# A change to a kernel

A Trainium2 kernel in raw Bass for eight cores. Each change is traced through the code before it is run; then its result is given, and at the end why.

## The reference

~~~python
import jax, jax.numpy as jnp
from jax import lax
import numpy as np
D_MODEL = 1024
BATCH = 4
SEQ = 4096
DEPTH = 1
CONV_DIM = D_MODEL
CONV_GROUPS = 8
CONV_K = 3
MLSTM_HEADS = 4
MLSTM_DQK = 128
MLSTM_DV = 256
MLSTM_DIM = MLSTM_HEADS * MLSTM_DV
CHUNK = 128
D_FF = 2816
N_MOD = 6
EPS = 1e-6
IN_SIZES = (CONV_DIM, CONV_DIM, CONV_DIM,
            MLSTM_HEADS * MLSTM_DQK, MLSTM_HEADS * MLSTM_DQK,
            MLSTM_DIM, MLSTM_DIM, MLSTM_HEADS, MLSTM_HEADS,
            D_MODEL, D_MODEL)
N_IN = 3 * CONV_DIM + 2 * MLSTM_HEADS * MLSTM_DQK + 2 * MLSTM_DIM + 2 * MLSTM_HEADS + 2 * D_MODEL
F_GATE_OFFSET = 3 * CONV_DIM + 2 * MLSTM_HEADS * MLSTM_DQK + 2 * MLSTM_DIM + MLSTM_HEADS
kernel_name = "hybrid_conv_mlstm_adaln_block"
def _split_points():
    pts, acc = [], 0
    for s in IN_SIZES[:-1]:
        acc += s
        pts.append(acc)
    return tuple(pts)
def rmsnorm(x, g):
    xf = x.astype(jnp.float32)
    y = xf * lax.rsqrt(jnp.mean(xf * xf, axis=-1, keepdims=True) + EPS)
    return (y * g.astype(jnp.float32)).astype(x.dtype)
def causal_dwconv(u, w):
    K = w.shape[0]
    S = u.shape[1]
    up = jnp.pad(u, ((0, 0), (K - 1, 0), (0, 0)))
    y = up[:, 0:S] * w[0]
    for j in range(1, K):
        y = y + up[:, j:j + S] * w[j]
    return y
def mlstm_chunkwise(q, k, v, i_raw, f_raw):
    B, H, S, DK = q.shape
    DV = v.shape[-1]
    L = CHUNK
    NC = S // L
    f32 = jnp.float32
    q = q.astype(f32).reshape(B, H, NC, L, DK) * (DK ** -0.5)
    k = k.astype(f32).reshape(B, H, NC, L, DK)
    v = v.astype(f32).reshape(B, H, NC, L, DV)
    log_i = i_raw.astype(f32).reshape(B, H, NC, L)
    log_f = jax.nn.log_sigmoid(f_raw.astype(f32)).reshape(B, H, NC, L)
    b = jnp.cumsum(log_f, axis=-1)
    g = b[..., -1]
    a = g[..., None] - b + log_i
    m_loc = jnp.max(a, axis=-1)
    w_loc = jnp.exp(a - m_loc[..., None])
    C_loc = jnp.einsum('bhcsk,bhcsv->bhckv', w_loc[..., None] * k, v)
    n_loc = jnp.einsum('bhcs,bhcsk->bhck', w_loc, k)
    def step(carry, xs):
        C, n, m = carry
        g_c, m_c, C_c, n_c = xs
        m_new = jnp.maximum(g_c + m, m_c)
        s_old = jnp.exp(g_c + m - m_new)
        s_new = jnp.exp(m_c - m_new)
        C_next = s_old[..., None, None] * C + s_new[..., None, None] * C_c
        n_next = s_old[..., None] * n + s_new[..., None] * n_c
        return (C_next, n_next, m_new), (C, n, m)
    init = (jnp.zeros((B, H, DK, DV), f32), jnp.zeros((B, H, DK), f32), jnp.zeros((B, H), f32))
    xs = (jnp.moveaxis(g, 2, 0), jnp.moveaxis(m_loc, 2, 0),
          jnp.moveaxis(C_loc, 2, 0), jnp.moveaxis(n_loc, 2, 0))
    _, (C_prev, n_prev, m_prev) = lax.scan(step, init, xs)
    C_prev = jnp.moveaxis(C_prev, 0, 2)
    n_prev = jnp.moveaxis(n_prev, 0, 2)
    m_prev = jnp.moveaxis(m_prev, 0, 2)
    tri = jnp.tril(jnp.ones((L, L), dtype=bool))
    Dlog = b[..., :, None] - b[..., None, :] + log_i[..., None, :]
    Dlog = jnp.where(tri, Dlog, -jnp.inf)
    inter = b + m_prev[..., None]
    m_t = jnp.maximum(inter, jnp.max(Dlog, axis=-1))
    wts = jnp.exp(Dlog - m_t[..., None]) * jnp.einsum('bhctk,bhcsk->bhcts', q, k)
    s_inter = jnp.exp(inter - m_t)
    num = jnp.einsum('bhcts,bhcsv->bhctv', wts, v) \
        + s_inter[..., None] * jnp.einsum('bhctk,bhckv->bhctv', q, C_prev)
    den = jnp.sum(wts, axis=-1) + s_inter * jnp.einsum('bhctk,bhck->bhct', q, n_prev)
    h = num / jnp.maximum(jnp.abs(den), jnp.exp(-m_t))[..., None]
    return h.reshape(B, H, S, DV)
def mixer(h, w_in, b_in, conv_mix_w, mlstm_head_g, w_proj_conv, w_proj_mlstm, w_out):
    B, S, _ = h.shape
    proj = h @ w_in + b_in
    xin, bg, cg, q, k, v, o, ig, fg, gate_c, gate_m = jnp.split(proj, _split_points(), axis=-1)
    y_conv = bg * causal_dwconv(cg * xin, conv_mix_w)
    p_conv = y_conv @ w_proj_conv
    H = MLSTM_HEADS
    to_heads = lambda t, d: t.reshape(B, S, H, d).transpose(0, 2, 1, 3)
    hm = mlstm_chunkwise(to_heads(q, MLSTM_DQK), to_heads(k, MLSTM_DQK), to_heads(v, MLSTM_DV),
                         ig.transpose(0, 2, 1), fg.transpose(0, 2, 1))
    hm = hm.transpose(0, 2, 1, 3).astype(h.dtype)
    hm = rmsnorm(hm, mlstm_head_g)
    hm = jax.nn.sigmoid(o).reshape(B, S, H, MLSTM_DV) * hm
    p_mlstm = hm.reshape(B, S, MLSTM_DIM) @ w_proj_mlstm
    z = jax.nn.sigmoid(gate_c) * p_conv + jax.nn.sigmoid(gate_m) * p_mlstm
    return z @ w_out
def conv_ffn(h, w_up, conv_ffn_w, w_down):
    up = h @ w_up
    a, gt = jnp.split(up, 2, axis=-1)
    a = causal_dwconv(a, conv_ffn_w)
    return (jax.nn.silu(a) * gt) @ w_down
def setup_inputs(seed: int = 0) -> dict:
    key = jax.random.key(seed)
    ks = jax.random.split(key, 20)
    f32 = jnp.float32
    nrm = lambda k, shape, scale: jax.random.normal(k, shape, f32) * scale
    b_in = nrm(ks[6], (DEPTH, N_IN), 0.01)
    f_bias = jnp.linspace(3.0, 6.0, MLSTM_HEADS, dtype=f32)
    b_in = b_in.at[:, F_GATE_OFFSET:F_GATE_OFFSET + MLSTM_HEADS].add(f_bias)
    return {
        "x": nrm(ks[0], (BATCH, SEQ, D_MODEL), 1.0),
        "c": nrm(ks[1], (BATCH, D_MODEL), 1.0),
        "w_ada": nrm(ks[2], (DEPTH, D_MODEL, N_MOD * D_MODEL), 0.5 * D_MODEL ** -0.5),
        "b_ada": nrm(ks[3], (DEPTH, N_MOD * D_MODEL), 0.01),
        "g_norm_mix": 1.0 + nrm(ks[4], (DEPTH, D_MODEL), 0.05),
        "w_in": nrm(ks[5], (DEPTH, D_MODEL, N_IN), D_MODEL ** -0.5),
        "b_in": b_in,
        "conv_mix_w": nrm(ks[7], (DEPTH, CONV_K, CONV_DIM), CONV_K ** -0.5),
        "mlstm_head_g": 1.0 + nrm(ks[8], (DEPTH, MLSTM_HEADS, MLSTM_DV), 0.05),
        "w_proj_conv": nrm(ks[9], (DEPTH, CONV_DIM, D_MODEL), CONV_DIM ** -0.5),
        "w_proj_mlstm": nrm(ks[10], (DEPTH, MLSTM_DIM, D_MODEL), MLSTM_DIM ** -0.5),
        "w_out": nrm(ks[11], (DEPTH, D_MODEL, D_MODEL), D_MODEL ** -0.5),
        "g_norm_ffn": 1.0 + nrm(ks[12], (DEPTH, D_MODEL), 0.05),
        "w_up": nrm(ks[13], (DEPTH, D_MODEL, 2 * D_FF), D_MODEL ** -0.5),
        "conv_ffn_w": nrm(ks[14], (DEPTH, CONV_K, D_FF), CONV_K ** -0.5),
        "w_down": nrm(ks[15], (DEPTH, D_FF, D_MODEL), D_FF ** -0.5),
        "g_final": 1.0 + nrm(ks[16], (D_MODEL,), 0.05),
    }
def reference(x, c, w_ada, b_ada, g_norm_mix, w_in, b_in, conv_mix_w, mlstm_head_g,
              w_proj_conv, w_proj_mlstm, w_out, g_norm_ffn, w_up, conv_ffn_w, w_down, g_final):
    for l in range(DEPTH):
        mod = jax.nn.silu(c) @ w_ada[l] + b_ada[l]
        sh1, sc1, gt1, sh2, sc2, gt2 = jnp.split(mod[:, None, :], N_MOD, axis=-1)
        h = rmsnorm(x, g_norm_mix[l]) * (1.0 + sc1) + sh1
        x = x + gt1 * mixer(h, w_in[l], b_in[l], conv_mix_w[l], mlstm_head_g[l],
                            w_proj_conv[l], w_proj_mlstm[l], w_out[l])
        h = rmsnorm(x, g_norm_ffn[l]) * (1.0 + sc2) + sh2
        x = x + gt2 * conv_ffn(h, w_up[l], conv_ffn_w[l], w_down[l])
    return rmsnorm(x, g_final)
~~~

## The kernel

This version passes the check below. Parts that the changes do not touch are left out, as marked.

~~~python
import itertools
import numpy as np
import concourse.bass as bass
import concourse.mybir as mybir
from concourse.bass_utils import run_bass_kernel_spmd
from contextlib import ExitStack
F32 = mybir.dt.float32
BF16 = mybir.dt.bfloat16
AF = mybir.ActivationFunctionType
ALU = mybir.AluOpType
AX = mybir.AxisListType
D = 1024
NIN = 8200
DFF = 2816
EPS = 1e-6
O_XIN, O_BG, O_CG, O_Q, O_K, O_V, O_O, O_IG, O_FG, O_GC, O_GM = 0, 1024, 2048, 3072, 3584, 4096, 5120, 6144, 6148, 6152, 7176
NSLOT = 6
NFF = 22
HAL = 4
NPF = 16
PLAST = 124
C0 = 16
NTP = C0 + 1024
PC_B, PC_ADA, PC_GMIX, PC_GFFN, PC_CW, PC_CWF, PC_GH, PC_BG, PC_FLAG, PC_C = 0, 56, 104, 112, 120, 144, 210, 218, 226, 227
NPC = 235
# ... lines 26 to 31 left out
def RL(name, n):
    return [Res(f"{name}{i}") for i in range(n)]
class Sched:
    def __init__(self, nc, es):
        self.nc = nc
        self.engs = {"pe": nc.tensor, "act": nc.scalar, "dve": nc.vector, "pool": nc.gpsimd, "sp": nc.sync}
        self.sem = {k: es.enter_context(nc.semaphore("s_" + k)) for k in self.engs}
# ... lines 39 to 46 left out
        for q in self.dq:
            for i, s in enumerate(self.dq[q]["sems"]):
                self.semobj[(q, i)] = s
    def _deps(self, e, reads, writes, own=False):
# ... lines 51 to 68 left out
    def _wait(self, e, deps):
        eng = self.engs[e]
        seen = self.seen[e]
        for k, v in deps.items():
            if seen.get(k, 0) >= v:
                continue
            eng.wait_ge(self.semobj[k], v)
            seen[k] = v
# ... lines 77 to 84 left out
    def op(self, e, fn, reads=(), writes=(), inc=True, own=False):
        self._wait(e, self._deps(e, reads, writes, own))
        ins = fn(self.engs[e])
        if inc:
            ins.then_inc(self.sem[e], 1)
            self.cnt[e] += 1
            self.pending[e] = False
            ev = (e, self.cnt[e])
        else:
            self.pending[e] = True
            ev = (e, self.cnt[e] + 1)
        self._mark(ev, reads, writes)
        return ins
    def dma(self, q, out, in_, reads=(), writes=(), **kw):
        dq = self.dq[q]
        i = dq["next"]
        dq["next"] = (i + 1) % len(dq["sems"])
        deps = self._deps(q, reads, writes)
        if dq["vals"][i] > 0:
            k = (q, i)
            if deps.get(k, 0) < dq["vals"][i]:
                deps[k] = dq["vals"][i]
        self._wait(q, deps)
        ins = self.engs[q].dma_start(out=out, in_=in_, **kw)
        ins.then_inc(dq["sems"][i], 16)
        dq["vals"][i] += 16
        self._mark(((q, i), dq["vals"][i]), reads, writes)
        return ins
    def reuse(self, news, olds):
        for n in news:
            for o in olds:
                if o.w is not None:
                    k, v = o.w
                    if n.r.get(k, 0) < v:
                        n.r[k] = v
                for k, v in o.r.items():
                    if n.r.get(k, 0) < v:
                        n.r[k] = v
    def barrier(self, engines=("pe", "act", "dve"), queues=("sp",)):
# ... lines 124 to 128 left out
        for e in engines:
            self._wait(e, {k: v for k, v in deps.items() if k != e or e in ("act", "dve")})
# ... lines 131 to 134 left out
def _build(plan, rec):
    nc = bass.Bass("TRN2", target_bir_lowering=False)
    dram = lambda name, shape, kind="ExternalInput": nc.dram_tensor(name, list(shape), F32, kind=kind).ap()
    x_d = dram("xin", [4096, D])
# ... lines 139 to 142 left out
    wg_d = dram("w_gate", [128, 64])
# ... lines 144 to 152 left out
    with ExitStack() as es:
        S = Sched(nc, es)
# ... lines 155 to 161 left out
        pcol = sb("pcol_t", [128, NPC])
        modc = sb("modc", [128, 48])
        G1 = sb("G1", [128, 8])
        G2 = sb("G2", [128, 8])
# ... lines 166 to 168 left out
        wgate = sb("wgate", [128, 8, 8], BF16)
        gt1bc = sb("gt1bc", [128, D], BF16)
        gt2bc = sb("gt2bc", [128, D], BF16)
# ... lines 172 to 178 left out
        wslot = [sb(f"wslot{i}", [128, 8, 512], BF16) for i in range(NSLOT)]
        xt = [sb(f"xt{i}", [128, D]) for i in range(2)]
        xnb = [sb(f"xnb{i}", [128, D], BF16) for i in range(4)]
# ... lines 182 to 188 left out
        psum = es.enter_context(nc.psum_tensor("psum", [128, 8, 512], F32))
# ... lines 190 to 197 left out
        def at(region, o, shape, dt=F32):
            n = 1
            for s_ in shape[1:]:
                n *= s_
            b0 = off[region] + o
            if dt == BF16:
                assert b0 % 4 == 0 and (n * 2) % 4 == 0, (region, o, shape)
                v = flat[0:shape[0], b0 // 4:b0 // 4 + n // 2].bitcast(BF16)
            else:
                v = flat[0:shape[0], b0 // 4:b0 // 4 + n]
            if len(shape) == 3:
                v = v.rearrange("p (a b) -> p a b", b=shape[2])
            elif len(shape) == 4:
                v = v.rearrange("p (a b c) -> p a b c", b=shape[2], c=shape[3])
            return v
        hT = at("A", 0, [128, 8, NTP], BF16)
        sgoT = at("B", 0, [128, 8, NTP], BF16)
        qT = at("C", 0, [128, 4, NTP], BF16)
        kT = at("C", 8320, [128, 4, NTP], BF16)
        zT = at("C", 0, [128, 8, NTP], BF16)
        ktok = at("D", 0, [128, 9, 512], BF16)
# ... lines 219 to 224 stand in the diff
        sgf_t = [at("F", 0, [128, NTP]), at("F", 8336, [128, NTP])]
        Sm = [at("F", 12512 + i * 1024, [128, 4, 128], BF16) for i in range(2)]
        Xs = [at("F", 14560, [128, 4, 257])]
        sg_t = [at("F", i * 2080, [128, NTP], BF16) for i in range(2)]
# ... lines 229 to 234 left out
        xnp = ([at("D", i * 2048, [128, D], BF16) for i in range(13)] + [at("E", i * 2048, [128, D], BF16) for i in range(3)])
        kwp = at("B", 0, [128, 16, 512], BF16)
        hTp = [at("F", i * 8192, [128, 8, 512], BF16) for i in range(2)]
        MT = at("F", 0, [128, 8, 512], BF16)
        nsb = at("F", 16384, [128, 512])
# ... lines 240 to 246 stand in the diff
        r_gt1, r_gt2, r_gfin, r_bv, r_bk, r_sqj, r_mc, r_uh, r_ah, r_y = (
            Res(n) for n in ("gt1", "gt2", "gfin", "bv", "bk", "sqj", "mc", "uh", "ah", "y"))
        r_C32, r_Cb = RL("C32_", 4), RL("Cb_", 4)
        r_stat = RL("stat", 64)
        r_ada1 = Res("ada1")
        state = {"bank": 0, "xt": 0, "xnb": 0, "stat": 0, "slot": 0, "resv": set()}
        def next_bank():
            b = state["bank"]
            while b in state["resv"]:
                b = (b + 1) % 8
            state["bank"] = (b + 1) % 8
            return b
# ... lines 259 to 263 left out
        def stat_col():
            c = state["stat"]
            state["stat"] = (c + 1) % 64
            return stat[:, c:c + 1], r_stat[c]
        def spec_src(spec):
# ... lines 269 to 275 stand in the diff
            _, _, kc, ncol = spec
# ... lines 277 to 283 stand in the diff
                W["issue"] += 1
        def load_w(name, t, kc=8, ncol=512):
            spec = (name, t, kc, ncol)
            if plan is None:
                rec.append(spec)
                i = state["slot"]
                state["slot"] = (i + 1) % NSLOT
                issue_w(i, spec)
                return i
            pump_w()
            k = W["use"]
            assert plan[k] == spec, (k, plan[k], spec)
            assert k in W["slot_of"], f"weight tile {k} {spec} has no slot"
            W["use"] += 1
            return W["slot_of"][k]
        def free_w(*slots):
            if plan is None:
                return
# ... lines 302 to 313 stand in the diff
                                               fill=0.0, base=0, channel_multiplier=1), reads=[r_const], writes=[r_const])
        S.op("pool", lambda e: e.memset(maskf[:], 1.0), writes=[r_const])
        S.op("pool", lambda e: e.affine_select(out=maskf[:], in_=maskf[:], pattern=[[1, 128]], compare_op=ALU.is_ge,
                                               fill=0.0, base=0, channel_multiplier=-1), reads=[r_const], writes=[r_const])
# ... lines 318 to 346 left out
        def ada_bcast(n, dst, r_dst, half):
            si = load_w("ada", n * T)
            row0 = half * 512 + (0 if n < 6 else 1024)
# ... lines 350 to 360 left out
        SH1, SH2 = 0, 24
# ... lines 362 to 371 left out
        def norm_to(src, r_src, dst, r_dst, p=128):
            rs, r_rs = rms_rstd(src, r_src, p)
            S.op("dve", lambda e: e.tensor_scalar(out=dst, in0=src, scalar1=rs, scalar2=None, op0=ALU.mult),
                 reads=list(r_src) + [r_rs], writes=[r_dst])
        def load_x(row0, p=128, after=()):
            i = state["xt"]
            state["xt"] = 1 - i
            S.dma("sp", xt[i][0:p, :], x_d[row0:row0 + p, :], reads=after, writes=[r_xt[i]])
            return i
        def xproc(row0, p=128, after=()):
            i = load_x(row0, p, after)
            j = state["xnb"]
# ... lines 384 to 390 stand in the diff
                c = 0
                for a, r_a, p in tiles:
                    S.op("pe", lambda e: e.matmul(psum[:, b, c:c + p], lhsT=a[0:p, k * 128:(k + 1) * 128], rhs=identb[0:p, 0:p], start=True, stop=True),
                         reads=[r_a, r_const], writes=[r_bank[b]], inc=(c + p == n))
                    c += p
                if k % 2 == 0:
                    S.op("act", lambda e: e.activation(out=dst[:, k, col0:col0 + n], in_=psum[:, b, 0:n], func=AF.Identity,
                                                       bias=modc[:, sh0 + k:sh0 + k + 1], scale=G[:, k:k + 1]),
                         reads=[r_bank[b], r_G, r_mod], writes=[r_dst[k]])
                else:
# ... lines 401 to 406 stand in the diff
        def proj_blocks(si, wcol0, src, reads_of, tbs, evac, ncol=512, after=None):
            wv = slot_view(si, 8, ncol)
            for (t0, n) in tbs:
                b = next_bank()
# ... lines 411 to 517 left out
        def gate_mm(src, r_src, c, cols, p, b):
            for k in range(8):
                S.op("pe", lambda e: e.matmul(psum[0:p, b, c * 8:c * 8 + 8], lhsT=src[:, k, cols:cols + p], rhs=wgate[:, k, :],
                                              start=(k == 0), stop=(k == 7)),
                     reads=[r_src[k], r_wgate], writes=[r_bank[b]], inc=(k == 7))
        def gate_evac(raw, r_raw, b, c0, c1, p):
            S.op("dve", lambda e: e.tensor_tensor(out=raw[0:p, c0:c1, :], in0=psum[0:p, b, c0 * 8:c1 * 8].rearrange("p (c g) -> p c g", g=8),
                                                  in1=pcol[0:p, PC_BG:PC_BG + 8].rearrange("p (o g) -> p o g", o=1).to_broadcast([p, c1 - c0, 8]),
# ... lines 526 to 545 stand in the diff
        state["resv"] = {GBK}
        si_k = load_w("in", IN_K)
        def tgroup(g):
            transp([(xnp[c], r_xnp[c], PLAST if c == NPF - 1 else 128) for c in range(g * 4, g * 4 + 4)], hTp[g % 2], 0, r_hTp[g % 2], G1, r_G1, SH1)
        def kproj(c):
# ... lines 551 to 553 left out
            b = next_bank()
            for k in range(8):
                S.op("pe", lambda e: e.matmul(psum[0:p, b, :], lhsT=src[:, k, o:o + p], rhs=wslot[si_k][:, k, :], start=(k == 0), stop=(k == 7)),
                     reads=[r_src[k], r_wslot[si_k]], writes=[r_bank[b]], inc=(k == 7))
# ... lines 558 to 571 stand in the diff
        def stage_layout(first):
# ... lines 573 to 597 stand in the diff
            for g, cs in enumerate(groups):
                for c in cs:
                    gate_mm(hT, r_h[g], c, chunks[c][0], chunks[c][1], b)
            c0 = 0
# ... lines 602 to 605 left out
        def run_stage(st, r_h, hooks):
            chunks, tbs, groups = LAY[st]
            nch = len(chunks)
            first = st == 0
            gof = {c: g for g, cs in enumerate(groups) for c in cs}
            NT = tbs[-1][0] + tbs[-1][1]
            T0 = tbs[0][0]
            def rd_h(k, t0, n):
                return [r_h[g][k] for g in sorted({gof[c] for c in hit(chunks, t0, n)})]
            def tbi(t0, n):
                return [i for i, (a, m) in enumerate(tbs) if a < t0 + n and t0 < a + m]
            r_q = [[Res(f"q{h}_{i}") for i in range(len(tbs))] for h in range(4)]
            r_k = [[Res(f"k{h}_{i}") for i in range(len(tbs))] for h in range(4)]
            r_ktok, r_v = RL("ktok", nch), RL("vaug", nch)
# ... lines 620 to 627 left out
            def evk(h):
                def f(b, t0, n):
                    S.op("act", lambda e: e.activation(out=kT[:, h, t0:t0 + n], in_=psum[:, b, 0:n], func=AF.Identity,
                                                       bias=pcol[:, PC_B + 28 + h:PC_B + 29 + h]),
                         reads=[r_bank[b], r_pc], writes=[r_k[h][tbi(t0, n)[0]]])
                return f
            def vproj(c, si_v):
                t0, p, _ = chunks[c]
# ... lines 636 to 672 left out
            def at_A(c):
                j = c % 2
                t0, p, _ = chunks[c]
# ... lines 676 to 683 left out
            def at_old(c):
# ... lines 685 to 688 left out
            def at_X(c):
                j = c % 2
                t0, p, _ = chunks[c]
# ... lines 692 to 698 left out
            def at_new(c):
# ... lines 700 to 707 left out
            def at_den(c):
                j = c % 2
                p = chunks[c][1]
                S.op("dve", lambda e: e.scalar_tensor_tensor(out=d4[j][0:p].rearrange("p (h o) -> p h o", o=1), in0=Xs[0][0:p, :, 256:257], scalar=-1.0,
                                                             in1=Xs[0][0:p, :, 256:257], op0=ALU.mult, op1=ALU.max),
                     reads=[r_Xs[0]], writes=[r_d4[j]])
# ... lines 714 to 736 stand in the diff
                j = c % 4
                t0, p, _ = chunks[c]
                for half in range(2):
                    b = next_bank()
# ... lines 741 to 751 left out
            def unit_o(j):
# ... lines 753 to 755 left out
                def ev(b, t0, n):
                    S.op("act", lambda e: e.activation(out=sgf_t[j % 2][:, t0:t0 + n], in_=psum[:, b, 0:n], func=AF.Sigmoid,
                                                       bias=pcol[:, PC_B + 48 + j:PC_B + 49 + j]), reads=[r_bank[b], r_pc], writes=[r_sgf[j % 2]])
# ... lines 759 to 764 left out
            r_yc = RL("yc", 8)
            S.reuse([r_xs, r_u, r_t3], hooks["F"] + r_sgf)
            S.reuse(r_yc, hooks["E"])
            def unit_x(j):
# ... lines 769 to 775 left out
                def after():
# ... lines 777 to 779 left out
            def unit_c(j):
# ... lines 781 to 784 left out
                         reads=[r_bank[b], r_pc, r_xs], writes=[r_u])
                def after():
                    if first:
                        S.op("dve", lambda e: e.tensor_scalar(out=u_t[:, 2 + T0:2 + T0 + HAL], in0=u_t[:, 2 + T0:2 + T0 + HAL],
# ... lines 789 to 795 stand in the diff
                                                                     in1=t3_t[:, T0:NT], op0=ALU.mult, op1=ALU.add), reads=[r_u, r_pc, r_t3], writes=[r_t3])
                    if j % 4 == 3:
                        free_w(cur[("c", j // 4)])
                yield from proj_blocks(cur[("c", j // 4)], (j % 4) * 128, hT, rd_h, tbs, ev, after=after)
            def unit_b(j):
# ... lines 801 to 804 left out
                def after():
# ... lines 806 to 820 left out
            S.reuse([r_bada], hooks["F"])
            units = [unit_x(0), unit_c(0)]
            for j in range(1, 8):
                units += [unit_x(j), unit_b(j - 1)] + ([unit_ada(j + 3)] if first else []) + [unit_c(j)]
# ... lines 825 to 834 stand in the diff
            for pos, _, fn, c in todo:
                while nd < pos:
                    if next(blocks, 0) == 0:
                        break
# ... lines 839 to 841 left out
                pass
            state["resv"] = set()
            r_sg, r_zc = RL("sg", 2), RL("zc", 2)
            S.reuse(r_sg + r_zc, [r_xs, r_u, r_t3] + r_Sm + r_Xs + r_sgf)
# ... lines 846 to 851 stand in the diff
                    si_gc, si_pc = load_w("in", IN_GC + (j // 4) * T), load_w("pc", (j // 4) * T)
                    si_gm, si_pm = load_w("in", IN_GM + (j // 4) * T), load_w("pm", (j // 4) * T)
                wc = (j % 4) * 128
                def ev_g(b, t0, n, col):
# ... lines 856 to 860 left out
                def ev_pm(b, t0, n):
                    S.op("dve", lambda e: e.tensor_tensor(out=sg[:, t0:t0 + n], in0=psum[:, b, 0:n], in1=sg[:, t0:t0 + n], op=ALU.mult),
                         reads=[r_bank[b], r_s], writes=[r_s])
                    S.op("dve", lambda e: e.tensor_tensor(out=zT[:, j, t0:t0 + n], in0=sg[:, t0:t0 + n], in1=zc[:, t0:t0 + n], op=ALU.add),
                         reads=[r_s, r_c], writes=[r_z[j][tbi(t0, n)[0]]])
                proj(si_gc, wc, hT, rd_h, tbs, lambda b, t0, n: ev_g(b, t0, n, 32 + j))
# ... lines 867 to 913 stand in the diff
            r_as, r_tf = RL("as", 2), RL("tf", 2)
            S.reuse(r_act[0:8], r_hm + r_sgo)
            S.reuse(r_act[8:16], [r for rr in r_z for r in rr])
            S.reuse(r_act[16:22] + r_as, r_sg + r_zc + [r_bada] + r_Sm + r_Xs)
            S.reuse(r_tf, r_yc)
            def up_a(j, si, parts):
# ... lines 920 to 932 left out
                cw = PC_CWF + j * 3
# ... lines 934 to 939 left out
            def up_g(j, si, parts):
                t3, r_t = t3f_t[j % 2], r_tf[j % 2]
                def ev(b, t0, n):
# ... lines 943 to 948 stand in the diff
            for j in range(NFF):
                if j % 4 == 0:
                    nc_ = min(4, NFF - j) * 128
# ... lines 952 to 961 stand in the diff
                if j == 1:
                    up_g(0, si_g, tbs)
                    prev = 1
                    continue
                up_a(j, si_a, tbs)
                if j % 4 == 3 or j == NFF - 1:
                    free_w(si_a)
# ... lines 969 to 993 stand in the diff
                    xv = x1v(c)
                    S.op("dve", lambda e: e.tensor_tensor(out=xv[:, i * 512:(i + 1) * 512], in0=psum[:, b, :], in1=xv[:, i * 512:(i + 1) * 512], op=ALU.add),
                         reads=[r_bank[b], r_x1[c]], writes=[r_x1[c]])
                    if i == 1:
                        rs, r_rs = rms_rstd(xv, [r_x1[c]])
                        S.op("dve", lambda e: e.scalar_tensor_tensor(out=xv, in0=xv, scalar=rs, in1=gfinbc[:], op0=ALU.mult, op1=ALU.mult),
# ... lines 1000 to 1008 stand in the diff
        sml = [sb(f"sml{i}", [128, 12]) for i in range(2)]
# ... lines 1010 to 1038 stand in the diff
        tbs0 = LAY[0][1]
        si_q = load_w("in", IN_Q)
        interleave(gates_prefix(NPF), [(lambda h=h: proj(si_q, h * 128, hT, rd_h, tbs0, evq(h))) for h in range(4)])
        free_w(si_q)
# ... lines 1043 to 1095 left out
        _, evq, evk, rd_h, ones_v, vproj = next(gen)
# ... lines 1097 to 1169 left out
    res = run_bass_kernel_spmd(nc, in_maps, core_ids=list(range(8)))
# ... lines 1171 to 1175 left out
~~~

## The check

Each version is built for the chip and then run in the instruction-level simulator with its race detector on. The run must end, and the outputs must be finite and agree with the reference within bounds. A version can fail by a data race, a semaphore race, a deadlock, NaN or inf, wrong values, a read of memory that it has not written, or a refusal by the build. The simulator fills memory that was never written with NaN and refuses most reads of bytes that still belong to an earlier tile.

## Change 1, to the kernel above

~~~diff
--- before.py
+++ after.py
@@ -219,6 +219,7 @@
         vaug = at("D", 9216, [128, 9, 4, 257], BF16)
         ycT = at("E", 0, [128, 8, NTP], BF16)
         x1 = at("D", 0, [128, 8, D])
+        xt += [at("C", i * 4096, [128, D]) for i in range(4)] + [at("A", i * 4096, [128, D]) for i in range(4)]
         xs_t = at("F", 0, [128, NTP])
         u_t = at("F", 4160, [128, NTP + 2])
         t3_t = at("F", 8336, [128, NTP])
@@ -240,7 +241,7 @@
         shn = [at("F", 18432 + i * 2048, [128, 512]) for i in range(2)]
         bkbc = at("E", 3 * 2048, [128, 512], BF16)
         r_wslot = RL("wslot", NSLOT)
-        r_xt = RL("xt", 2)
+        r_xt = RL("xt", 10)
         r_xnb = RL("xnb", 4)
         r_bank = RL("bank", 8)
         r_const, r_pc, r_mod, r_G1, r_G2, r_scol, r_wgate = (Res(n) for n in ("const", "pc", "mod", "G1", "G2", "scol", "wgate"))
@@ -269,7 +270,7 @@
             name, t, kc, ncol = spec
             src = {"ada": wada_d, "in": win_d, "pc": wpc_d, "pm": wpm_d, "out": wout_d, "ua": wua_d, "ug": wug_d, "dn": wdn_d}[name]
             return src[:, t:t + kc * ncol]
-        W = {"issue": 0, "use": 0, "free": list(range(NSLOT)), "slot_of": {}}
+        W = {"issue": 0, "use": 0, "free": list(range(NSLOT)), "slot_of": {}, "limit": 5}
         def slot_view(i, kc, ncol):
             return wslot[i][:].rearrange("p k n -> p (k n)")[:, 0:kc * ncol].rearrange("p (k n) -> p k n", n=ncol)
         def issue_w(i, spec):
@@ -277,7 +278,7 @@
             S.dma("pool", slot_view(i, kc, ncol).rearrange("p k n -> p (k n)"), spec_src(spec), writes=[r_wslot[i]],
                   max_dma_last_dim=8192)
         def pump_w():
-            while W["free"] and W["issue"] < len(plan):
+            while W["free"] and W["issue"] < min(W["limit"], len(plan)):
                 i = W["free"].pop(0)
                 issue_w(i, plan[W["issue"]])
                 W["slot_of"][W["issue"]] = i
@@ -302,12 +303,19 @@
             for i in slots:
                 W["free"].append(i)
             pump_w()
+        def allow_w(limit, res):
+            if plan is None:
+                return
+            k, v = res.w
+            S._wait("pool", {k: v})
+            W["limit"] = limit
+            pump_w()
         T = 4096
         IN_X, IN_B, IN_C, IN_Q, IN_K, IN_V, IN_O, IN_GC, IN_GM = (t * T for t in (0, 2, 4, 6, 7, 8, 10, 12, 14))
         S.dma("sp", pcol[:], pcol_d, writes=[r_pc])
+        S.dma("pool", wgate[:].rearrange("p k n -> p (k n)"), wg_d, writes=[r_wgate])
         if plan is not None:
             pump_w()
-        S.dma("pool", wgate[:].rearrange("p k n -> p (k n)"), wg_d, writes=[r_wgate])
         S.dma("pool", bkbc, brow_d[:, 0:512].partition_broadcast(128), writes=[r_bk])
         S.op("pool", lambda e: e.memset(identf[:], 1.0), writes=[r_const])
         S.op("pool", lambda e: e.affine_select(out=identf[:], in_=identf[:], pattern=[[-1, 128]], compare_op=ALU.is_equal,
@@ -384,7 +392,10 @@
             state["xnb"] = (j + 1) % 4
             norm_to(xt[i][0:p, :], [r_xt[i]], xnb[j][0:p, :], r_xnb[j], p)
             return j
-        def transp(tiles, dst, col0, r_dst, G, r_G, sh0):
+        def transp(*a):
+            for _ in transp_blocks(*a):
+                pass
+        def transp_blocks(tiles, dst, col0, r_dst, G, r_G, sh0):
             n = sum(p for _, _, p in tiles)
             for k in range(8):
                 b = next_bank()
@@ -401,6 +412,8 @@
                     S.op("dve", lambda e: e.tensor_scalar(out=dst[:, k, col0:col0 + n], in0=psum[:, b, 0:n], scalar1=G[:, k:k + 1],
                                                           scalar2=modc[:, sh0 + k:sh0 + k + 1], op0=ALU.mult, op1=ALU.add),
                          reads=[r_bank[b], r_G, r_mod], writes=[r_dst[k]])
+                if k in (3, 7):
+                    yield
         def proj(*a, **kw):
             for _ in proj_blocks(*a, **kw):
                 pass
@@ -526,20 +539,37 @@
                                                   op=ALU.add), reads=[r_bank[b], r_pc], writes=[r_raw])
         r_xnp, r_kwp = RL("xnp", NPF), RL("kwp", NPF)
         r_hTp = [[Res(f"hTp{i}_{k}") for k in range(8)] for i in range(2)]
-        def xprefix(c, after=()):
-            p = PLAST if c == NPF - 1 else 128
-            i = load_x(c * 128, p, after)
-            norm_to(xt[i][0:p, :], [r_xt[i]], xnp[c][0:p, :], r_xnp[c], p)
+        xseq = [(c * 128, PLAST if c == NPF - 1 else 128) for c in range(NPF)] + [(2048 - HAL, HAL)] + [(2048 + i * 128, 128) for i in range(8)]
+        xbuf = [n % 10 for n in range(NPF)] + [n % 6 for n in range(9)]
+        XQ = {"n": 0, "held": {}}
+        def ask_x(upto=len(xseq)):
+            while XQ["n"] < min(upto, len(xseq)) and xbuf[XQ["n"]] not in XQ["held"]:
+                n = XQ["n"]
+                i = xbuf[n]
+                row0, p = xseq[n]
+                S.dma("sp", xt[i][0:p, :], x_d[row0:row0 + p, :], writes=[r_xt[i]])
+                XQ["held"][i] = n
+                XQ["n"] += 1
+        def norm_x(n, dst, r_dst):
+            i = xbuf[n]
+            assert XQ["held"][i] == n
+            p = xseq[n][1]
+            norm_to(xt[i][0:p, :], [r_xt[i]], dst[0:p, :], r_dst, p)
+            del XQ["held"][i]
+            ask_x()
+        def xprefix(c):
+            norm_x(c, xnp[c], r_xnp[c])
         S.dma("pool", bvbc[:], brow_d[:, 512:1536].partition_broadcast(128), writes=[r_bv])
-        for c in range(2):
-            xprefix(c)
+        ask_x(4)
+        if plan is not None:
+            k_, v_ = r_wslot[W["slot_of"][2]].w
+            S._wait("sp", {k_: v_})
         ada_cols(2)
         ada_cols(3)
         ada_cols(0)
-        si_last = W["slot_of"][2] if plan is not None else 2
-        r_gate_x = r_wslot[si_last]
-        for c in range(2, 4):
-            xprefix(c, [r_gate_x])
+        ask_x()
+        for c in range(4):
+            xprefix(c)
         ada_cols(1)
         gain(G1, r_G1, 8, PC_GMIX)
         GBK = 7
@@ -558,14 +588,24 @@
             S.op("dve", lambda e: e.tensor_tensor(out=kwp[0:p, c, :], in0=psum[0:p, b, :], in1=bkbc[0:p, :], op=ALU.add),
                  reads=[r_bank[b], r_bk], writes=[r_kwp[c]])
             gate_mm(src, r_src, c, o, p, GBK)
+        front_tiles = []
+        def front_norm(f):
+            j = state["xnb"]
+            state["xnb"] = (j + 1) % 4
+            norm_x(NPF + f, xnb[j], r_xnb[j])
+            front_tiles.append((xnb[j], r_xnb[j], xseq[NPF + f][1]))
         tgroup(0)
         for g in range(4):
             for i in range(4):
-                if g < 3 and i < 4:
+                if g < 3:
                     xprefix(g * 4 + 4 + i)
+                elif i < 3:
+                    front_norm(i)
                 if g < 3 and i == 3:
                     tgroup(g + 1)
                 kproj(g * 4 + i)
+            if g == 1:
+                allow_w(6, r_xt[xbuf[13]])
         gate_evac(graw, r_graw, GBK, 0, NPF - 1, 128)
         gate_evac(graw, r_graw, GBK, NPF - 1, NPF, PLAST)
         state["resv"] = set()
@@ -573,25 +613,17 @@
             if first:
                 chunks = [(C0 - HAL, HAL, 2048 - HAL)] + [(C0 + i * 128, 128, 2048 + i * 128) for i in range(8)]
                 tbs = [(C0 - HAL, 512), (C0 - HAL + 512, 258), (C0 - HAL + 770, 258)]
-                groups = [[0], [1, 2, 3, 4], [5, 6, 7, 8]]
+                groups = [[0, 1, 2], [3, 4, 5], [6, 7, 8]]
             else:
                 chunks = [(C0 + i * 128, 128, 3072 + i * 128) for i in range(8)]
                 tbs = [(C0, 512), (C0 + 512, 512)]
-                groups = [[0, 1, 2, 3], [4, 5, 6, 7]]
+                groups = [[0, 1, 2], [3, 4, 5], [6, 7]]
             return chunks, tbs, groups
         LAY = [stage_layout(True), stage_layout(False)]
         def new_h(name, groups):
             return [[Res(f"{name}{g}_{k}") for k in range(8)] for g in range(len(groups))]
         def hit(chunks, t0, n):
             return [c for c, (a, p, _) in enumerate(chunks) if a < t0 + n and t0 < a + p]
-        def front(st, r_h, g):
-            chunks, _, groups = LAY[st]
-            tiles = []
-            for c in groups[g]:
-                t0, p, row0 = chunks[c]
-                j = xproc(row0, p)
-                tiles.append((xnb[j], r_xnb[j], p))
-            return lambda: transp(tiles, hT, chunks[groups[g][0]][0], r_h[g], G1, r_G1, SH1)
         def stage_gates(st, r_h):
             chunks, _, groups = LAY[st]
             b = next_bank()
@@ -714,23 +746,24 @@
                 S.op("dve", lambda e: e.tensor_tensor(out=d4[j][0:p], in0=d4[j][0:p], in1=dmin[0:p, c * 4:c * 4 + 4], op=ALU.max),
                      reads=[r_d4[j], r_gout], writes=[r_d4[j]])
                 S.op("dve", lambda e: e.reciprocal(out=d4[j][0:p], in_=d4[j][0:p]), reads=[r_d4[j]], writes=[r_d4[j]])
-            def at_sq(c):
+            def at_sq(c, hh):
                 j = c % 2
                 p = chunks[c][1]
-                for h in range(4):
+                for h in hh:
                     S.op("act", lambda e: e.activation(out=sqj[0:p, h * 256:(h + 1) * 256], in_=Xs[0][0:p, h, 0:256], func=AF.Square,
                                                        scale=d4[j][0:p, h:h + 1], accum_out=s4[j][0:p, h:h + 1]),
                          reads=[r_Xs[0], r_d4[j]], writes=[r_sqj, r_s4[j]])
-                S.op("act", lambda e: e.activation(out=s4[j][0:p], in_=s4[j][0:p], func=AF.Sqrt, scale=1.0 / 256, bias=EPS), reads=[r_s4[j]], writes=[r_s4[j]])
+                if 3 in hh:
+                    S.op("act", lambda e: e.activation(out=s4[j][0:p], in_=s4[j][0:p], func=AF.Sqrt, scale=1.0 / 256, bias=EPS), reads=[r_s4[j]], writes=[r_s4[j]])
             def at_f(c):
                 j = c % 2
                 p = chunks[c][1]
                 S.op("dve", lambda e: e.reciprocal(out=f4[j][0:p], in_=s4[j][0:p]), reads=[r_s4[j]], writes=[r_f4[j]])
                 S.op("dve", lambda e: e.tensor_tensor(out=f4[j][0:p], in0=f4[j][0:p], in1=d4[j][0:p], op=ALU.mult), reads=[r_f4[j], r_d4[j]], writes=[r_f4[j]])
-            def at_hm(c):
+            def at_hm(c, hh):
                 j, jh = c % 2, c % 4
                 p = chunks[c][1]
-                for h in range(4):
+                for h in hh:
                     S.op("act", lambda e: e.activation(out=hm[jh][0:p, h * 256:(h + 1) * 256], in_=Xs[0][0:p, h, 0:256], func=AF.Identity, scale=f4[j][0:p, h:h + 1]),
                          reads=[r_Xs[0], r_f4[j]], writes=[r_hmb[jh]])
             def at_D(c):
@@ -789,7 +822,7 @@
                                                               scalar1=pcol[:, PC_FLAG:PC_FLAG + 1], scalar2=None, op0=ALU.mult), reads=[r_u, r_pc], writes=[r_u])
                     S.op("dve", lambda e: e.tensor_copy(out=uhalo[:, j, :], in_=u_t[:, NT:NT + 2]), reads=[r_u], writes=[r_uh])
                     cw = PC_CW + j * 3
-                    S.op("act", lambda e: e.activation(out=t3_t[:, T0:NT], in_=u_t[:, 2 + T0:NT + 2], func=AF.Identity, scale=pcol[:, cw + 2:cw + 3]),
+                    S.op("dve", lambda e: e.tensor_scalar(out=t3_t[:, T0:NT], in0=u_t[:, 2 + T0:NT + 2], scalar1=pcol[:, cw + 2:cw + 3], scalar2=None, op0=ALU.mult),
                          reads=[r_u, r_pc], writes=[r_t3])
                     for s_ in (1, 0):
                         S.op("dve", lambda e: e.scalar_tensor_tensor(out=t3_t[:, T0:NT], in0=u_t[:, s_ + T0:NT + s_], scalar=pcol[:, cw + s_:cw + s_ + 1],
@@ -825,10 +858,12 @@
             units += ([unit_ada(11)] if first else []) + [unit_b(7)]
             nblk = 24 * len(tbs) + (8 if first else 0)
             blocks = itertools.chain(*units)
-            parts = [(0.0, at_K), (0.0, at_A), (0.3, at_X), (0.4, at_new), (0.4, at_den), (0.5, at_sq), (0.65, at_f), (0.75, at_hm), (1.3, at_D)]
-            per = nblk / (nch + 0.5)
+            lo, hi = (0, 1), (2, 3)
+            parts = [(-0.7, at_K), (-0.7, at_A), (0.2, at_X), (0.3, at_new), (0.3, at_den), (0.45, lambda c: at_sq(c, lo)), (0.55, lambda c: at_sq(c, hi)),
+                     (0.65, at_f), (0.75, lambda c: at_hm(c, lo)), (0.85, lambda c: at_hm(c, hi)), (1.45, at_D)]
+            per = nblk / (nch + 0.6)
             todo = [((c + f) * per, i, fn, c) for c in range(nch) for i, (f, fn) in enumerate(parts)]
-            todo += [((c + 0.6) * per, 99, at_old, c + 1) for c in range(-1, nch - 1)]
+            todo += [((c + 0.5) * per, 99, at_old, c + 1) for c in range(-1, nch - 1)]
             todo.sort(key=lambda t: t[:2])
             state["resv"] = set(range(XB, XB + 4))
             nd = 0
@@ -846,6 +881,20 @@
             r_z = [[Res(f"z{j}_{i}") for i in range(len(tbs))] for j in range(8)]
             for j in range(8):
                 S.reuse(r_z[j], [r for h in range(4) for r in r_q[h] + r_k[h]])
+            si_w = []
+            r_x1 = RL("x1_", nch)
+            def x1v(c):
+                ci = c - 1 if first else c
+                return x1[:, ci, :]
+            def ask_res(lo_, hi_):
+                for c in range(nch):
+                    t0, p, row0 = chunks[c]
+                    ci = c - 1 if first else c
+                    if p == 128 and lo_ <= ci < hi_:
+                        S.reuse([r_x1[c]], (r_ktok + r_v if ci < 7 else []) + (r_yc if ci >= 6 else []))
+                        S.dma("sp", x1[:, ci, :], x_d[row0:row0 + 128, :], writes=[r_x1[c]])
+            xi_halo = load_x(chunks[0][2], chunks[0][1]) if first else None
+            ask_res(0, 6)
             for j in range(8):
                 sg, zc, r_s, r_c = sg_t[j % 2], zc_t[j % 2], r_sg[j % 2], r_zc[j % 2]
                 if j % 4 == 0:
@@ -867,47 +916,57 @@
                 proj(si_pc, wc, ycT, lambda k, t0, n: [r_yc[k]], tbs, ev_pc)
                 if j % 4 == 3:
                     free_w(si_gc, si_pc)
+                if j == 7:
+                    ask_res(6, 8)
                 proj(si_gm, wc, hT, rd_h, tbs, lambda b, t0, n: ev_g(b, t0, n, 40 + j))
+                if j in (6, 7):
+                    i = j - 6
+                    si_w.append(load_w("out", i * T))
+                    S.op("dve", lambda e: e.tensor_tensor(out=wslot[si_w[i]][:], in0=wslot[si_w[i]][:],
+                                                          in1=gt1bc[:, i * 512:(i + 1) * 512].rearrange("p (o n) -> p o n", o=1).to_broadcast([128, 8, 512]),
+                                                          op=ALU.mult), reads=[r_wslot[si_w[i]], r_gt1], writes=[r_wslot[si_w[i]]])
                 proj(si_pm, wc, sgoT, lambda k, t0, n: [r_hm[c] for c in hit(chunks, t0, n)], tbs, ev_pm)
                 if j % 4 == 3:
                     free_w(si_gm, si_pm)
-            si_w = [load_w("out", i * T) for i in range(2)]
-            for i in range(2):
-                S.op("dve", lambda e: e.tensor_tensor(out=wslot[si_w[i]][:], in0=wslot[si_w[i]][:],
-                                                      in1=gt1bc[:, i * 512:(i + 1) * 512].rearrange("p (o n) -> p o n", o=1).to_broadcast([128, 8, 512]),
-                                                      op=ALU.mult), reads=[r_wslot[si_w[i]], r_gt1], writes=[r_wslot[si_w[i]]])
-            r_x1 = RL("x1_", nch)
-            S.reuse(r_x1, r_ktok + r_v + r_yc)
             r_h2 = new_h("h2", groups)
             for g in range(len(groups)):
                 S.reuse(r_h2[g], [r for gg in r_h for r in gg])
-            pend = None
-            def x1v(c):
-                ci = c - 1 if first else c
-                return x1[:, ci, :]
-            for g, cs in enumerate(groups):
-                tiles = []
-                for c in cs:
-                    t0, p, row0 = chunks[c]
-                    xi = load_x(row0, p)
-                    halo = p < 128
-                    dst, r_d = (xt[xi][0:p, :], r_xt[xi]) if halo else (x1v(c), r_x1[c])
-                    for i in range(2):
-                        b = next_bank()
-                        for k in range(8):
-                            S.op("pe", lambda e: e.matmul(psum[0:p, b, :], lhsT=zT[:, k, t0:t0 + p], rhs=wslot[si_w[i]][:, k, :], start=(k == 0), stop=(k == 7)),
-                                 reads=[r_z[k][q_] for q_ in tbi(t0, p)] + [r_wslot[si_w[i]]], writes=[r_bank[b]], inc=(k == 7))
-                        S.op("dve", lambda e: e.tensor_tensor(out=dst[:, i * 512:(i + 1) * 512], in0=psum[0:p, b, :], in1=xt[xi][0:p, i * 512:(i + 1) * 512],
-                                                              op=ALU.add), reads=[r_bank[b], r_xt[xi]], writes=[r_d])
-                    if pend is not None:
-                        pend()
-                        pend = None
-                    jx = state["xnb"]
-                    state["xnb"] = (jx + 1) % 4
-                    norm_to(dst, [r_d], xnb[jx][0:p, :], r_xnb[jx], p)
-                    tiles.append((xnb[jx], r_xnb[jx], p))
-                pend = (lambda tiles=tiles, g=g, cs=cs: transp(tiles, hT, chunks[cs[0]][0], r_h2[g], G2, r_G2, SH2))
-            free_w(*si_w)
+            tiles2 = [[] for _ in groups]
+            def out_chunk(g, c):
+                t0, p, row0 = chunks[c]
+                halo = p < 128
+                dst, r_d = (xt[xi_halo][0:p, :], r_xt[xi_halo]) if halo else (x1v(c), r_x1[c])
+                for i in range(2):
+                    b = next_bank()
+                    for k in range(8):
+                        S.op("pe", lambda e: e.matmul(psum[0:p, b, :], lhsT=zT[:, k, t0:t0 + p], rhs=wslot[si_w[i]][:, k, :], start=(k == 0), stop=(k == 7)),
+                             reads=[r_z[k][q_] for q_ in tbi(t0, p)] + [r_wslot[si_w[i]]], writes=[r_bank[b]], inc=(k == 7))
+                    S.op("dve", lambda e: e.tensor_tensor(out=dst[:, i * 512:(i + 1) * 512], in0=psum[0:p, b, :], in1=dst[:, i * 512:(i + 1) * 512],
+                                                          op=ALU.add), reads=[r_bank[b], r_d], writes=[r_d])
+                    yield
+                jx = state["xnb"]
+                state["xnb"] = (jx + 1) % 4
+                norm_to(dst, [r_d], xnb[jx][0:p, :], r_xnb[jx], p)
+                tiles2[g].append((xnb[jx], r_xnb[jx], p))
+                yield
+            def transp2(g):
+                yield from transp_blocks(tiles2[g], hT, chunks[groups[g][0]][0], r_h2[g], G2, r_G2, SH2)
+            def drain(*gens):
+                gens = list(gens)
+                while gens:
+                    for g_ in list(gens):
+                        try:
+                            next(g_)
+                        except StopIteration:
+                            gens.remove(g_)
+            rest = list(groups[2])
+            for i, c in enumerate(groups[0] + groups[1]):
+                if i == 4:
+                    drain(out_chunk(1, c), transp2(0))
+                else:
+                    drain(out_chunk(0 if i < 3 else 1, c))
+            for i, c in enumerate(rest[:-1]):
+                drain(out_chunk(2, c), *([transp2(1)] if i == 1 else []))
             def rd_h2(k, t0, n):
                 return [r_h2[g][k] for g in sorted({gof[c] for c in hit(chunks, t0, n)})]
             r_act = RL("act", NFF)
@@ -943,6 +1002,16 @@
                     S.op("dve", lambda e: e.tensor_tensor(out=act_t[j][:, t0:t0 + n], in0=psum[:, b, 0:n], in1=t3[:, t0:t0 + n], op=ALU.mult),
                          reads=[r_bank[b], r_t], writes=[r_act[j]])
                 proj(si, (j % 4) * 128, hT, rd_h2, parts, ev, min(4, NFF - j // 4 * 4) * 128)
+            KS = [(0, 8), (8, 8), (16, 6)]
+            si_dn = [[], []]
+            def dn_tile(i):
+                k0, kn = KS[len(si_dn[i])]
+                s_ = load_w("dn", (i * 22 + k0) * 512, kn, 512)
+                si_dn[i].append(s_)
+                wv = slot_view(s_, kn, 512)
+                S.op("dve", lambda e: e.tensor_tensor(out=wv, in0=wv,
+                                                      in1=gt2bc[:, i * 512:(i + 1) * 512].rearrange("p (o n) -> p o n", o=1).to_broadcast([128, kn, 512]),
+                                                      op=ALU.mult), reads=[r_wslot[s_], r_gt2], writes=[r_wslot[s_]])
             head, tail = tbs[:1], tbs[1:]
             gsl = {}
             prev = None
@@ -952,10 +1021,11 @@
                     gsl[j // 4] = (load_w("ua", j * 1024, 8, nc_), load_w("ug", j * 1024, 8, nc_))
                 si_a, si_g = gsl[j // 4]
                 if j == 0:
+                    drain(out_chunk(2, rest[-1]), *([transp2(1)] if len(rest) == 2 else []))
+                    free_w(*si_w)
                     up_a(0, si_a, head)
                     up_a(1, si_a, head)
-                    pend()
-                    pend = None
+                    drain(transp2(2))
                     up_a(0, si_a, tail)
                     up_a(1, si_a, tail)
                     continue
@@ -969,25 +1039,20 @@
                 up_g(j - 1, gsl[(j - 1) // 4][1], tbs)
                 if (j - 1) % 4 == 3:
                     free_w(gsl[(j - 1) // 4][1])
+                if j == NFF - 1:
+                    dn_tile(0)
+            dn_tile(0)
             up_g(NFF - 1, gsl[(NFF - 1) // 4][1], tbs)
+            dn_tile(0)
             free_w(gsl[(NFF - 1) // 4][1])
-            KS = [(0, 8), (8, 8), (16, 6)]
             main = [c for c in range(nch) if chunks[c][1] == 128]
             jobs = hooks.get("during_down", lambda *_: [])([r for gg in r_h2 for r in gg])
             for i in range(2):
-                si_d = []
-                for k0, kn in KS:
-                    s_ = load_w("dn", (i * 22 + k0) * 512, kn, 512)
-                    si_d.append(s_)
-                    wv = slot_view(s_, kn, 512)
-                    S.op("dve", lambda e: e.tensor_tensor(out=wv, in0=wv,
-                                                          in1=gt2bc[:, i * 512:(i + 1) * 512].rearrange("p (o n) -> p o n", o=1).to_broadcast([128, kn, 512]),
-                                                          op=ALU.mult), reads=[r_wslot[s_], r_gt2], writes=[r_wslot[s_]])
                 for c in main:
                     t0 = chunks[c][0]
                     b = next_bank()
                     for jj in range(NFF):
-                        s_ = si_d[jj // 8]
+                        s_ = si_dn[i][jj // 8]
                         wv = slot_view(s_, KS[jj // 8][1], 512)
                         S.op("pe", lambda e: e.matmul(psum[:, b, :], lhsT=act_t[jj][:, t0:t0 + 128], rhs=wv[:, jj % 8, :], start=(jj == 0), stop=(jj == NFF - 1)),
                              reads=[r_act[jj], r_wslot[s_]], writes=[r_bank[b]], inc=(jj == NFF - 1))
@@ -1000,9 +1065,11 @@
                              reads=[r_x1[c], r_rs, r_gfin], writes=[r_x1[c]])
                         orow = chunks[c][2] - 2048
                         S.dma("sp", y_d[orow:orow + 128, :], xv, reads=[r_x1[c]], writes=[r_y])
-                    elif jobs:
+                    elif c in main[2:5]:
+                        dn_tile(1)
+                    if jobs:
                         jobs.pop(0)()
-                free_w(*si_d)
+                free_w(*si_dn[i])
             for jb in jobs:
                 jb()
             hooks["out"] = {"B": r_act[0:8], "C": r_act[8:16], "F": r_act[16:22] + r_as, "D": r_x1 + r_tf, "E": r_x1 + r_tf}
@@ -1010,29 +1077,36 @@
         r_h0 = new_h("h0_", LAY[0][2])
         S.dma("sp", gfinbc[:], gfin_d.partition_broadcast(128), writes=[r_gfin])
         for g in range(3):
-            front(0, r_h0, g)()
+            S.reuse(r_h0[g], r_xt[6:10])
+        for g in range(3):
+            tiles, front_tiles = front_tiles[0:3], front_tiles[3:]
+            if g == 0:
+                front_norm(3)
+            transp(tiles, hT, LAY[0][0][g * 3][0], r_h0[g], G1, r_G1, SH1)
+            for f in range(g * 3 + 4, min(g * 3 + 7, 9)):
+                front_norm(f)
+        allow_w(1 << 30, r_xt[xbuf[NPF + 8]])
         stage_gates(0, r_h0)
         r_pre = r_xnp + r_kwp + [r_bk]
-        hooks0 = {"B": r_kwp, "C": [], "D": r_xnp, "E": r_xnp + [r_bk], "F": [r for i in range(2) for r in r_hTp[i]]}
+        hooks0 = {"B": r_kwp, "C": r_xt[2:6], "D": r_xnp, "E": r_xnp + [r_bk], "F": [r for i in range(2) for r in r_hTp[i]]}
         r_h1 = new_h("h1_", LAY[1][2])
         def during_down(olds):
-            for g in range(2):
+            for g in range(3):
                 S.reuse(r_h1[g], olds)
-            jobs = []
-            for g in range(2):
-                chunks, _, groups = LAY[1]
+            chunks, _, groups = LAY[1]
+            seq, late = [], []
+            for g in range(3):
                 tiles = []
                 for c in groups[g]:
                     def one(c=c, tiles=tiles):
                         t0, p, row0 = chunks[c]
                         j = xproc(row0, p)
                         tiles.append((xnb[j], r_xnb[j], p))
-                    jobs.append(one)
-                def last(g=g, tiles=tiles, prev=jobs.pop()):
-                    prev()
-                    transp(tiles, hT, LAY[1][0][LAY[1][2][g][0]][0], r_h1[g], G1, r_G1, SH1)
-                jobs.append(last)
-            return jobs
+                    seq.append([one] + late)
+                    late = []
+                late = [lambda g=g, tiles=tiles: transp(tiles, hT, chunks[groups[g][0]][0], r_h1[g], G1, r_G1, SH1)]
+            seq.append(late)
+            return [lambda fs=fs: [f_() for f_ in fs] for fs in seq]
         hooks0["during_down"] = during_down
         gen = run_stage(0, r_h0, hooks0)
         _, evq, evk, rd_h, ones_v, vproj = next(gen)
~~~

### Trace

1. Hunks in order.
- `xt` gains four [128,1024] fp32 views in region C (4096 bytes apart) and four in A; `r_xt` grows to 10.
- `W["limit"]` starts at 5, `pump_w` obeys it, `allow_w` raises it after a Pool wait; the `wgate` DMA moves earlier.
- `transp` becomes a generator with two yields.
- Prefix x loads go through `xseq`, `xbuf`, `ask_x`, `norm_x`; `front_norm` replaces `front`.
- Groups become triples.
- `at_sq` and `at_hm` are split in two, and attention positions shift.
- One conv op moves from ACT to DVE.
- Residual DMAs go straight into `x1`; `out` weights load at j=6 and 7.
- The output projection becomes `out_chunk`, interleaved with `transp2` by `drain`.
- `dn_tile` loads down weights early; `during_down` gets nine jobs.

2. Space. A holds `hT`, 8·1040·2 = 16640 bytes, and C holds `zT` of the same size. Four views end at 3·4096+4096 = 16384, so both fit. In the prefix, `kwp` is in B, `xnp` in D and E, `hTp` in F. No printed prefix tensor sits in A or C.

3. Who protects those bytes afterwards? For A, `S.reuse(r_h0[g], r_xt[6:10])` runs before the first front `transp`. For C, `hooks0` carries `"C": r_xt[2:6]`; the line consuming `hooks["C"]` is left out. Stage 1 already needs that key for `r_act[8:16]`, and `hooks0` had the key as `[]`. `next(gen)` runs after the last `front_norm`, so the readers are recorded by then.

4. Ring of x tiles. `ask_x(4)` issues n=0..3 to buffers 0..3. The second `ask_x()` issues 4..9 and stops at 10, since buffer 0 is held. `xprefix(0..3)` release 0..3, and 10..13 go there. `xprefix(4)` and `(5)` send 14 and 15 to 4 and 5; 16 needs buffer 0, held by 10. `xprefix(10)` releases it and 16 follows, then 17 after 11, and 18..21 after 12..15. `front_norm(0..2)` admit 22, 23 and 24 to 0, 1 and 2. Each `XQ["held"][i] == n` holds, the last being n=24 in buffer 2. The DVE read precedes `ask_x` in emission, so each refill carries the write-after-read wait through `r_xt`.

5. Does the weight limit starve a `load_w`? Tiles 0..3 are the four ada tiles (2, 3, 0, 1), tile 4 is `IN_K`; limit 5 covers these, and `slot_of[2]` exists when SP waits on it. `allow_w(6, r_xt[xbuf[13]])` runs after g=1, when buffer 3's last writer is n=13, already issued; it admits `IN_Q` to a free slot. The limit is lifted before `si_q = load_w(...)`. Pool waits only on a DMA already emitted, so no cycle arises.

6. `xnb` has four buffers. Fronts 0..2 take 0,1,2. At g=0 front 3 takes 3, tiles 0..2 are transposed, then 4,5,6 take 0,1,2. At g=1 tiles 3,4,5 (buffers 3,0,1) are transposed, then 7,8 take 3,0. At g=2 tiles 6,7,8 use 2,3,0. Nothing is overwritten unread. `front_tiles` is rebound in the enclosing scope that `front_norm` reads, so appends land in the new list. Widths are 260, 384, 384, each within one bank's 512.

7. Attention order. Could an earlier `at_A(c+1)` spoil chunk c? It writes `Sm[(c+1)%2]` at c+0.3, and the last reader, `at_X(c-1)`, stands at c-0.8. `at_old(c+1)` at c+0.5 still follows `at_new(c)` at c+0.3, and `at_X(c+1)` at c+1.2 follows. `Xs[0]` is overwritten at c+1.2, after the second `at_hm` at c+0.85. `at_K(c+1)` and `at_new(c)` nearly tie, and float rounding may pick the order. The `at_K` body is left out; `ktok` has nine chunk slots with one Res per chunk, so distinct chunks would not share bytes. `at_D(c)` at c+1.45 reads `hm[c%4]`, rewritten only for c+4. The last, nch+0.45, lies below nch+0.6.

8. Split parts. Each head writes its own `s4` column, and the Sqrt runs only when `3 in hh`. `at_f` at 0.65 follows both halves. The moved conv op is a DVE `tensor_scalar` from `u_t` (F 4160..8328) to `t3_t` (from 8336), a [128,1] scalar, all SBUF fp32: legal and disjoint.

9. Residual loads. Tiles ci 0..5 cover D bytes 0..24576, inside `ktok` plus `vaug` (9216+18504 = 27720). All chunk work has been emitted, so `r_ktok + r_v` hold the final readers. Tile 6 ends at 28672 and reuses both lists; tile 7 starts there and reuses `r_yc`. `ask_res(6, 8)` comes after j=7's `proj(si_pc, ...)`, the last `ycT` reader. The exact offset of E is left out, but tile 7 starts past the 27720 bytes of D's printed tensors. The in-place add reads `r_d`, so it waits for the DMA. The halo uses `xt[xi_halo]`, loaded once in stage 0.

10. `drain` and `xnb`. With start s, group 0 uses s..s+2, chunk index 3 uses s+3, and index 4 reuses s. Its rounds are: half 0, transpose k 0..3; half 1, transpose k 4..7; then the norm. The overwrite is emitted after every group 0 read. Index 7 (s+3) pairs with `transp2(1)` in both stages: by `i == 1` in stage 0, by `len(rest) == 2` in stage 1. The head block ends at column 524 (stage 0) or 528 (stage 1), needing groups 0 and 1 only; `transp2(2)` precedes the tail.

11. A hole is sought: `S.reuse(r_act[8:16], r_z ...)` snapshots before `out_chunk(2, rest[-1])` reads `zT`. Can `act_t[8]` overwrite those bytes too soon? The printed writer is DVE in `up_g`, reading a bank the PE fills much later. The Trainium skill's TensorE page states that matmuls start and complete in program order, so the wait on that later matmul's semaphore covers the earlier `zT` reads. Any write in `up_a`'s hidden lines that reads its projection's bank would likewise have to follow its projection. The hole closes through the data chain.

12. Slots. At j=6 four gate tiles plus `out` 0 make five. At j=7 gc and pc are freed, and `out` 1 fits. At j=21 one `ug` plus three `dn` tiles make four. After `ug` is freed, three `dn_tile(1)` calls on `main[2:5]` bring six of six. `si_dn[1]` has three entries before i=1. `gt1bc` and `gt2bc` come from ada units before these uses.

13. `during_down`: each fourth tile is normalised just before its group's transpose, so four `xnb` buffers are live and none is lost. Nine jobs meet sixteen pops. `r_h1` reuses all `r_h2` after every up projection is emitted.

14. Weighing: no fault was found. The riskiest access is the early writing of `zT`'s bytes by `act_t`, closed by the PE's in-order completion before `up_g`'s `reads=[r_bank[b], r_t]`. What remains is the hidden `at_K` body and the consumer of `hooks["C"]`. The forecast is a pass.

Verdict before the run: it passes the check (chance of passing: 83 in 100).

### Result

The version passed the check. It also gave the right result on a Trainium2 chip.

## Why change 1 passed

A near version gave wrong values:

~~~text
output 0 (4, 4096, 1024): relative error 1.348e-01 (under 2e-2 is asked for); farthest at (2, 360, 728): -0.3325522243976593 for 4.412951946258545
~~~

From that version to this one:

~~~diff
--- before.py
+++ after.py
@@ -944,6 +944,5 @@
                     S.op("dve", lambda e: e.tensor_tensor(out=dst[:, i * 512:(i + 1) * 512], in0=psum[0:p, b, :], in1=dst[:, i * 512:(i + 1) * 512],
                                                           op=ALU.add), reads=[r_bank[b], r_d], writes=[r_d])
-                    if i == 0:
-                        yield
+                    yield
                 jx = state["xnb"]
                 state["xnb"] = (jx + 1) % 4
@@ -967,6 +966,6 @@
                 else:
                     drain(out_chunk(0 if i < 3 else 1, c))
-            while len(rest) > 1:
-                drain(out_chunk(2, rest.pop(0)))
+            for i, c in enumerate(rest[:-1]):
+                drain(out_chunk(2, c), *([transp2(1)] if i == 1 else []))
             def rd_h2(k, t0, n):
                 return [r_h2[g][k] for g in sorted({gof[c] for c in hit(chunks, t0, n)})]
@@ -1023,5 +1022,5 @@
                 si_a, si_g = gsl[j // 4]
                 if j == 0:
-                    drain(out_chunk(2, rest.pop(0)), transp2(1))
+                    drain(out_chunk(2, rest[-1]), *([transp2(1)] if len(rest) == 2 else []))
                     free_w(*si_w)
                     up_a(0, si_a, head)
~~~

`xnb` has four buffers and the groups are triples (stage 1's last is a pair), so within one output pass chunk index 4 reuses the buffer of index 0, and index 7 that of index 3. `drain` advances `out_chunk` first, then `transp2`. With `yield` after both halves, the rounds emit half 0 and k 0..3, then half 1 and k 4..7; only the third round runs `norm_to`. The reused buffer is therefore written after its last transpose read. `if i == 1` (stage 0) and `len(rest) == 2` (stage 1) pair `transp2(1)` with index 7.

The near version yielded only after half 0, so half 1 and `norm_to` preceded k 4..7: index 0's buffer already held index 4. In stage 0 it also normalised index 7 before `transp2(1)` began, so index 3's tile was lost for all k. The semaphores follow emission order, so the result is finite wrong values with no race.

The message's farthest point, sequence 360, likely lies in that tile: 360 = 2·128 + 104, the third main chunk, index 3 of stage 0, if a core takes 2048 consecutive rows (that mapping is left out). The deciding rule comes from the code: readers must be emitted before their buffer is rewritten.

The trace in hindsight. Step 10 decided it: it walked the `drain` rounds and both pairings of index 7 correctly. Step 1, "`transp` becomes a generator": the generator is `transp_blocks`; `transp` still exhausts it. Step 13, "just before its group's transpose": the tiles are 3 and 6, each the first of the next group, normalised just before the previous group's transpose; the buffer conclusion stands. Step 14 ranks the `zT` bytes as riskiest, although the near version failed on `xnb`. Steps 3, 5, 7, 9 and 12 lean on left-out lines: the use of `hooks["C"]`, `ada_cols`, `at_K`, the offset of E, the ada units. The pass in the simulator and the right result on the chip settle step 14's two doubts for these runs.

To carry over. When generators that share a small buffer ring are interleaved, list the emission round by round and check that each buffer's last read is emitted before the write that reuses it, because tracked semaphores enforce only the order emitted.
